# A change to a kernel

A Trainium2 kernel in Tile. Each change is traced through the code before it is run; then its result is given, and at the end why.

## The inputs

From the reference program:

~~~python
D_MODEL = 2048
BATCH = 1
SEQ = 512
DEPTH = 2
N_MIXERS = 2
N_FOX = (DEPTH + 1) // 2
N_RWKV = DEPTH // 2
FOX_HEAD_DIM = 64
FOX_HEADS = D_MODEL // FOX_HEAD_DIM
Q_BLOCK = 128
RWKV_HEAD_DIM = 64
RWKV_HEADS = D_MODEL // RWKV_HEAD_DIM
DECAY_LORA = max(32, int(round(1.8 * math.sqrt(D_MODEL) / 32)) * 32)
ICLR_LORA = max(32, int(round(1.8 * math.sqrt(D_MODEL) / 32)) * 32)
VRES_LORA = max(32, int(round(1.3 * math.sqrt(D_MODEL) / 32)) * 32)
N_SHIFT_MIX = 6
NORM_EPS = 1e-6
LNX_EPS = 64e-5
kernel_name = "fox_rwkv7_interleaved_adaln_trunk"
_drawn_inputs = setup_inputs
def setup_inputs(seed: int = 0) -> dict:
    key = jax.random.key(seed)
    ks = iter(jax.random.split(key, 40))
    D, H = D_MODEL, FOX_HEADS
    def nrm(shape, scale):
        return jax.random.normal(next(ks), shape, jnp.float32) * scale
    def uni(shape, lo, hi):
        return jax.random.uniform(next(ks), shape, jnp.float32, minval=lo, maxval=hi)
    return {
        "x": nrm((BATCH, SEQ, D), 1.0),
        "c": nrm((BATCH, D), 1.0),
        "norm_w": 1.0 + nrm((DEPTH, D), 0.02),
        "w_mod": nrm((DEPTH, D, 3 * D), D ** -0.5),
        "b_mod": nrm((DEPTH, 3 * D), 0.02),
        "fox_w_in": nrm((N_FOX, D, 4 * D + H), D ** -0.5),
        "fox_b_f": uni((N_FOX, H), 1.0, 4.0),
        "fox_q_norm_w": 1.0 + nrm((N_FOX, FOX_HEAD_DIM), 0.02),
        "fox_k_norm_w": 1.0 + nrm((N_FOX, FOX_HEAD_DIM), 0.02),
        "fox_w_out": nrm((N_FOX, D, D), D ** -0.5),
        "rwkv_mu": uni((N_RWKV, N_SHIFT_MIX, D), 0.0, 1.0),
        "rwkv_w_in": nrm((N_RWKV, 4, D, D), D ** -0.5),
        "rwkv_w0": uni((N_RWKV, D), -6.0, -1.0),
        "rwkv_w1": nrm((N_RWKV, D, DECAY_LORA), D ** -0.5),
        "rwkv_w2": nrm((N_RWKV, DECAY_LORA, D), 0.5 * DECAY_LORA ** -0.5),
        "rwkv_a0": nrm((N_RWKV, D), 0.1),
        "rwkv_a1": nrm((N_RWKV, D, ICLR_LORA), D ** -0.5),
        "rwkv_a2": nrm((N_RWKV, ICLR_LORA, D), 0.5 * ICLR_LORA ** -0.5),
        "rwkv_v0": nrm((N_RWKV, D), 0.1),
        "rwkv_v1": nrm((N_RWKV, D, VRES_LORA), D ** -0.5),
        "rwkv_v2": nrm((N_RWKV, VRES_LORA, D), 0.5 * VRES_LORA ** -0.5),
        "rwkv_k_k": 0.85 + nrm((N_RWKV, D), 0.02),
        "rwkv_k_a": 1.0 + nrm((N_RWKV, D), 0.02),
        "rwkv_r_k": nrm((N_RWKV, RWKV_HEADS, RWKV_HEAD_DIM), 0.1),
        "rwkv_lnx_w": 1.0 + nrm((N_RWKV, D), 0.02),
        "rwkv_lnx_b": nrm((N_RWKV, D), 0.02),
        "rwkv_w_out": nrm((N_RWKV, D, D), D ** -0.5),
    }
def setup_inputs(seed=0):
    import zlib
    import numpy as np
    out = dict(_drawn_inputs(seed))
    spreads = {}
    factors = {'norm_w': 3.114,
     'fox_q_norm_w': 8.0,
     'fox_k_norm_w': 8.0,
     'rwkv_a0': 3.169,
     'rwkv_v0': 2.924,
     'rwkv_lnx_w': 40.631,
     'rwkv_lnx_b': 39.123,
     'rwkv_k_k': 4.902,
     'rwkv_k_a': 2.676}
    for name, (base, spread) in spreads.items():
        noise = np.random.default_rng([zlib.crc32(name.encode()), seed]).standard_normal(out[name].shape)
        drawn = base * np.exp(spread * noise) if base else spread * noise
        out[name] = __import__('jax').numpy.asarray(drawn.astype(out[name].dtype))
    for name, factor in factors.items():
        out[name] = (out[name] * factor).astype(out[name].dtype)
    return out
~~~

## The kernel

This version passes the check below. Parts that the changes do not touch are left out, as marked.

~~~python
from contextlib import ExitStack, contextmanager
from heapq import heappop, heappush
import numpy as np
import concourse.bass as bass
import concourse.tile as tile
from concourse import mybir
from concourse.masks import make_identity
F = mybir.dt.float32
R = mybir.dt.float32r
AF = mybir.ActivationFunctionType
OP = mybir.AluOpType
AX = mybir.AxisListType
PSUM = bass.MemoryType.PSUM
DRAM = bass.MemoryType.DRAM
P = 128
T = 512
D = 2048
KT = D // P
WK = 4
H = 32
DH = 64
C = 64
NCH = T // C
LW, LA_, LV = 96, 96, 64
NS0 = 32 + 6 * P
NS1 = 6 * P
NL = LW + LA_ + LV
EDEC = float(np.exp(-0.5))
LN2 = float(np.log(2.0))
V_NW, V_BM, V_MU = 0, 2, 8
V_W0, V_A0, V_V0, V_KK, V_KA, V_RK, V_LW, V_LB = 14, 15, 16, 17, 18, 19, 20, 21
NV = 22
def wtiles(w):
    n = w.shape[1] // P
    return np.ascontiguousarray(w.reshape(KT, P, n, P).transpose(2, 1, 0, 3))
def lay(x, c, norm_w, w_mod, b_mod, fox_w_in, fox_b_f, fox_q_norm_w, fox_k_norm_w,
# ... lines 37 to 61 left out
    o["qkw"] = ac(np.stack([np.tile(fox_q_norm_w[0], 2), np.tile(fox_k_norm_w[0], 2)], 1))
# ... lines 63 to 65 left out
    def __init__(self, tc, engine):
        self.tc, self.engine, self.on, self.last, self.clock = tc, engine, False, None, None
    def __getattr__(self, name):
        f = getattr(self.engine, name)
        def issue(*a, **k):
            with ExitStack() as s:
                if self.on and self.last is not None:
                    s.enter_context(self.tc.issue_after(self.last.ins))
                self.last = f(*a, **k)
            if self.clock and name in ("matmul", "transpose"):
                o, n = a[0], 1
                for d in o.shape[1:]:
                    n *= d
                self.clock.t += (1 if a[2].dtype == R else 4) * n * o.shape[0] / P / 2400
            return self.last
        return issue
    @contextmanager
    def behind(self):
        on, self.on = self.on, True
        yield
        self.on = on
class Flow:
    def __init__(self):
        self.t, self.n, self.heap = 0, 0, []
    def start(self, at, task):
        self.n += 1
        heappush(self.heap, (at, self.n, task))
    def run(self):
        while self.heap and self.heap[0][0] <= self.t:
            at, _, task = heappop(self.heap)
            d = next(task, None)
            if d is not None:
                self.start(max(at, self.t - 0.8) + d, task)
    def drain(self):
        while self.heap:
            self.t = max(self.t, self.heap[0][0])
            self.run()
def body(ctx, tc, a, out, dbg=None, stop=0):
    nc = tc.nc
    pe, act, dve, pool, sp = (InOrder(tc, e) for e in (nc.tensor, nc.scalar, nc.vector,
                                                       nc.gpsimd, nc.sync))
    dbg = dbg or {}
    cp = ctx.enter_context(tc.tile_pool(name="cp", bufs=1))
    wp = ctx.enter_context(tc.tile_pool(name="wp", bufs=4))
# ... lines 110 to 112 left out
    def act_pool(name, bufs):
        ast.close()
        cur["a"] = ast.enter_context(tc.tile_pool(name=name, bufs=bufs, side="right",
                                                   reuse_waits="tile"))
    pst = ExitStack()
    ctx.callback(pst.close)
    def psum(name, **tags):
        pst.close()
        cur["p"] = pst.enter_context(tc.tile_pool(name=name, bufs=1, space=PSUM,
                                                  reuse_waits="tile"))
        cur["t"] = tags
        assert sum(tags.values()) <= 8
    dr = ctx.enter_context(tc.tile_pool(name="dr", bufs=1, space=DRAM))
    def bank(tag, bufs=None):
        return cur["p"].tile([P, T], F, tag=tag, bufs=cur["t"][tag], name=tag)
    vecs = cp.tile([P, NV, KT], F, name="vecs")
    sp.dma_start(vecs, a["vecs"])
    qkw = cp.tile([P, 2], F, name="qkw")
    sp.dma_start(qkw, a["qkw"])
    bf = cp.tile([32, 1], F, name="bf")
    sp.dma_start(bf, a["bf"])
    ident = cp.tile([P, P], F, name="ident")
    make_identity(nc, ident)
    blk = cp.tile([P, P], F, name="blk")
# ... lines 137 to 139 left out
    onesD = cp.tile([P, P], F, name="onesD")
    pool.memset(onesD, 1.0 / D)
    eps = cp.tile([P, 1], F, name="eps")
    pool.memset(eps, 1e-6)
    one = cp.tile([P, 1], F, name="one")
    pool.memset(one, 1.0)
    qwn = cp.tile([P, 1], F, name="qwn")
    pool.tensor_scalar(qwn, qkw[:, 0:1], DH ** -0.5, None, op0=OP.mult)
    bsc = cp.tile([P, 2, KT], F, name="bsc")
    for l in range(2):
        pool.tensor_scalar(bsc[:, l, :], vecs[:, V_BM + 3 * l + 1, :], 1.0, None, op0=OP.add)
    omu = cp.tile([P, 6, KT], F, name="omu")
    pool.tensor_scalar(omu, vecs[:, V_MU:V_MU + 6, :], -1.0, 1.0, op0=OP.mult, op1=OP.add)
    mraw = cp.tile([P, 6, KT], F, name="mraw")
    shift = cp.tile([P, 2, KT], F, name="shift")
    scale = cp.tile([P, 2, KT], F, name="scale")
    gate = cp.tile([P, 2, KT], F, name="gate")
    lneps = cp.tile([P, 1], F, name="lneps")
    pool.memset(lneps, 64e-5)
    lnb = cp.tile([P, 1], F, name="lnb")
    pool.memset(lnb, 10.0 * LN2)
    center = cp.tile([P, P], F, name="center")
    pool.tensor_tensor(out=center, in0=ident, in1=blk, op=OP.subtract)
    blkr = cp.tile([P, P], R, name="blkr")
    act.activation(blkr, blk, AF.Copy)
    centerr = cp.tile([P, P], R, name="centerr")
    act.activation(centerr, center, AF.Copy)
    vfT = dr.tile([KT, P, T], F, name="vfT")
    x1d = dr.tile([KT, P, T], F, name="x1d")
    qrow = dr.tile([4, H, T], F, name="qrow")
    krow = dr.tile([4, H, T], F, name="krow")
    h1d = dr.tile([KT, P, T + 1], F, name="h1d")
    eId = dr.tile([KT, P, NCH * (C + 1)], F, name="eId")
    atd = dr.tile([KT, P, NCH, C], F, name="atd")
    bkd = dr.tile([KT, P, 2, NCH, C], F, name="bkd")
    qtd = dr.tile([KT, P, NCH, C], F, name="qtd")
    mld = dr.tile([4, P, 32, 32], F, name="mld")
    qld = dr.tile([4, P, 32, 32], F, name="qld")
    kTd = dr.tile([KT, P, T], F, name="kTd")
    ipd = dr.tile([KT, P, T], F, name="ipd")
    aad = dr.tile([KT, P, T], F, name="aad")
    svd = dr.tile([KT, P, T], F, name="svd")
    rTd = dr.tile([KT, P, T], F, name="rTd")
    vvd = dr.tile([KT, P, T], F, name="vvd")
    vtd = dr.tile([KT, T, P], F, name="vtd")
    ypd = dr.tile([KT, P, T], F, name="ypd")
    gd = dr.tile([KT, P, T], F, name="gd")
    def act_hi(hi, src):
        act.activation(hi, src, AF.Copy)
    def split(hi, lo, src):
        act_hi(hi, src)
        dve.tensor_tensor(out=lo, in0=src, in1=hi, op=OP.subtract)
    def new_act(k):
        hi = cur["a"].tile([P, T], R, tag="hi", name="hi")
        lo = cur["a"].tile([P, T], R, tag="lo", name="lo")
        return hi, lo
    def wload(src, nk, m, tag="", pool_=None, bufs=None):
        q = pool_ or wp
        raw = q.tile([P, nk, m], F, tag="raw" + tag, name="raw", bufs=bufs or (3 if q is wp else None))
        sp.dma_start(raw, src)
        hi = q.tile([P, nk, m], R, tag="whi" + tag, name="whi", bufs=bufs)
        lo = q.tile([P, nk, m], R, tag="wlo" + tag, name="wlo", bufs=bufs)
        split(hi, lo, raw)
        return hi, lo
    def mm3(o, w, k, x, first, last, m0=0, m1=P):
        wh, wl = w
        xh, xl = x
        pe.matmul(o, wh[:, k, m0:m1], xh, start=first, stop=False)
        pe.matmul(o, wl[:, k, m0:m1], xh, start=False, stop=False)
        pe.matmul(o, wh[:, k, m0:m1], xl, start=False, stop=last)
    def proj(src, A):
        o = bank("pj")
        for h in range(0, KT, WK):
            w = wload(src[:, h:h + WK, :], WK, P)
            for k in range(WK):
                mm3(o, w, k, A[h + k], h + k == 0, h + k == KT - 1)
        return o
    def mod_unit(mp, cb, l, part, t):
        w = mp.tile([P, D], F, tag="wm", name="wm")
# ... lines 219 to 232 left out
    def silu_c(mp):
        cb = mp.tile([P, D], F, name="cb", bufs=1)
        sp.dma_start(cb, a["c"].broadcast_to([P, D]))
        i = act.activation(cb, cb, AF.Silu)
        return cb, i
    def table(name, after):
        with tc.issue_after(after.ins):
            i = act.preload_act_table_set(name)
        return tc.issue_after(i.ins)
    def mix(q, hp, n, k, to):
        m = q.tile([P, T], F, tag="m", name="m")
        act.activation(m, hp[:, 1:], AF.Copy, scale=omu[:, n, k:k + 1])
        dve.scalar_tensor_tensor(out=m, in0=hp[:, 0:T], scalar=vecs[:, V_MU + n, k:k + 1],
                                 in1=m, op0=OP.mult, op1=OP.add)
        split(to[0], to[1], m)
    def rstd_of(q, src, e, ev, tag, refine=True, bufs=None):
        r = q.tile([P, T], F, tag=tag, name=tag, bufs=bufs)
        act.activation(r, src, AF.Ln, bias=e)
        act.activation(r, r, AF.Exp, scale=-0.5)
        if refine:
            u = q.tile([P, T], F, tag=tag + "u", name=tag + "u", bufs=1)
            dve.scalar_tensor_tensor(out=u, in0=src, scalar=ev, in1=r, op0=OP.add, op1=OP.mult)
            dve.scalar_tensor_tensor(out=u, in0=u, scalar=-0.5, in1=r, op0=OP.mult, op1=OP.mult)
            dve.scalar_tensor_tensor(out=r, in0=u, scalar=1.5, in1=r, op0=OP.add, op1=OP.mult)
        return r
    A = []
    act_pool("ap0", 16)
    psum("ps0", pj=3, ss=1, S=2, tr=1, pv=1)
    with ExitStack() as s0:
        rp = s0.enter_context(tc.tile_pool(name="rp0", bufs=1, reuse_waits="tile"))
        with tc.tile_pool(name="st0", bufs=2, reuse_waits="tile") as q, tc.tile_pool(name="mod0", bufs=2, reuse_waits="tile") as mp:
# ... lines 264 to 267 left out
            for k in range(KT):
                x = rp.tile([P, T], F, tag=f"r{k}", name=f"x{k}")
                sp.dma_start(x, a["xT"][k])
                xs.append(x)
                sq = q.tile([P, T], F, tag="sq", name="sq")
# ... lines 273 to 278 left out
            for k in range(KT):
# ... lines 280 to 282 left out
                xn = q.tile([P, T], F, tag="xn", name="xn")
# ... lines 284 to 290 left out
        og = [rp.tile([P, T], F, tag=f"r{k}", name=f"og{k}") for k in range(KT)]
        def gates(fp, q):
            u = q.tile([32, T], F, tag="u", name="u", bufs=1)
            act.activation(u, fp[0:32], AF.Identity, bias=bf)
            e = q.tile([32, T], F, tag="e", name="e", bufs=1)
# ... lines 296 to 298 left out
            lf = q.tile([32, T], F, tag="lf", name="lf", bufs=1)
            dve.scalar_tensor_tensor(out=lf, in0=u, scalar=0.0, in1=e, op0=OP.min,
                                     op1=OP.subtract)
            on = q.tile([32, T], F, tag="on", name="on", bufs=1)
            pool.memset(on, 1.0)
            cum = q.tile([32, T], F, tag="cum", name="cum", bufs=1)
            dve.tensor_tensor_scan(out=cum, data0=on, data1=lf, initial=0.0, op0=OP.mult,
                                   op1=OP.add)
            for sg, row, r0 in ((1.0, qrow, 2), (-1.0, krow, 0)):
                hr = q.tile([32, T], R, tag=f"cr{r0}", name="cr", bufs=1)
                hi = q.tile([32, T], F, tag=f"ch{r0}", name="ch", bufs=1)
                lo = q.tile([32, T], F, tag=f"cl{r0}", name="cl", bufs=1)
# ... lines 311 to 318 left out
        with tc.tile_pool(name="fg", bufs=1, reuse_waits="tile") as q:
            gates(st[0], q)
        with tc.tile_pool(name="at", bufs=2, reuse_waits="tile") as q:
            cmask = q.tile([P, T], F, name="cmask", bufs=1)
# ... lines 323 to 325 left out
            def means(o, x, tag):
                h = q.tile([P, T], R, tag=tag + "h", name="h", bufs=1)
                l = q.tile([P, T], R, tag=tag + "l", name="l", bufs=1)
                split(h, l, x)
                pe.matmul(o, blkr, h, start=True, stop=False)
                pe.matmul(o, blkr, l, start=False, stop=True)
            def qknorm(o, wcol):
                sq = q.tile([P, T], F, tag="sq", name="sq", bufs=1)
                act.activation(sq, o, AF.Square)
                ss = bank("ss")
                means(ss, sq, "sq")
                r = rstd_of(q, ss, eps, 1e-6, "rs", bufs=1)
                t = q.tile([P, T], F, tag="t", name="t")
                dve.scalar_tensor_tensor(out=t, in0=o, scalar=wcol, in1=r, op0=OP.mult,
                                         op1=OP.mult)
                return t
            HS = (slice(0, 64), slice(64, 128))
            def heads(oq, ok, j):
# ... lines 344 to 346 left out
                qs, ks = (q.tile([68, 2, T], R, tag=n + "2", name=n + "2") for n in "qk")
                pool.dma_start(qs[64:68], qrow[:, 2 * j:2 * j + 2, :])
                pool.dma_start(ks[64:68], krow[:, 2 * j:2 * j + 2, :])
                for h in range(2):
                    s, t = HS[h], HS[1 - h]
                    q1, k1 = (q.tile([P, T], R, tag=f"{n}1{h}", name=n + "1") for n in "qk")
# ... lines 353 to 361 left out
            def values(o, j):
                vT = q.tile([P, T], F, tag="vT", name="vT", bufs=1)
                act.activation(vT, o, AF.Copy)
                sp.dma_start(vfT[j], vT)
                tr = bank("tr")
                for i in range(4):
                    pe.transpose(tr[:, i * P:(i + 1) * P], vT[:, i * P:(i + 1) * P], ident)
                v = q.tile([P, 4, P], F, tag="vt", name="vt")
                dve.tensor_copy(v, tr.rearrange("p (i c) -> p i c", i=4))
                return v
            def attend(j, qk, v):
                pT = []
                for h in range(2):
                    pr = q.tile([P, 10 * P], F, tag="pr", name="pr")
                    off = [0, 1, 3, 6]
                    for i in range(4):
                        n = P * (i + 1)
                        S = bank("S")
# ... lines 380 to 383 left out
                        Sm = q.tile([P, T], F, tag="Sm", name="Sm")
                        mx = q.tile([P, 3], F, tag="mx", name="mx", bufs=4)
# ... lines 386 to 393 left out
                        rc = q.tile([P, 1], F, tag="rc", name="rc", bufs=4)
# ... lines 395 to 397 left out
                    for b in range(4):
# ... lines 399 to 403 left out
                        t = q.tile([P, m], F, tag=f"pT{h}{b}", name="pT", bufs=1)
# ... lines 405 to 427 left out
        r1 = s0.enter_context(tc.tile_pool(name="r1", bufs=1))
        with tc.tile_pool(name="oz", bufs=2, reuse_waits="tile") as q, tc.tile_pool(name="mod1", bufs=2, reuse_waits="tile") as mp:
            cb, _ = silu_c(mp)
            for j in range(KT):
# ... lines 432 to 434 left out
                z = q.tile([P, T], F, tag="z", name="z")
                act.activation(z, o, AF.Silu)
                dve.tensor_tensor(out=og[j], in0=og[j], in1=z, op=OP.mult)
            G = []
# ... lines 439 to 441 left out
            acc = q.tile([P, T], F, name="acc", bufs=1)
            for j in range(KT):
                mod_unit(mp, cb, 1, 0, j)
                mod_unit(mp, cb, 1, 2, j)
                xr = q.tile([P, T], F, tag="xr", name="xr")
                sp.dma_start(xr, a["xT"][j])
                o = proj(a["wo0"][j], G)
                x = rp.tile([P, T], F, tag=f"r{j}", name=f"x1{j}")
# ... lines 450 to 457 left out
                else:
                    sq = q.tile([P, T], F, tag="sq", name="sq")
# ... lines 460 to 468 left out
        A = []
        ks = [bank(t) for t in ("pj", "pj", "x", "x", "S", "S")]
        with tc.tile_pool(name="st1", bufs=2, reuse_waits="tile") as q:
            for k in range(KT):
                xn = q.tile([P, T], F, tag="xn", name="xn")
                dve.tensor_tensor(out=xn, in0=x1[k], in1=rstd1, op=OP.mult)
                hp = q.tile([P, T + 1], F, tag="hp", name="hp")
# ... lines 476 to 484 left out
    def col(v, j):
        return vecs[:, v, j:j + 1]
    def load(q, src, tag, shape=(P, T), bufs=None):
        t = q.tile(list(shape), F, tag=tag, name=tag, bufs=bufs)
        sp.dma_start(t, src)
        return t
    def c3(t):
        return t.rearrange("p (c t) -> p c t", c=NCH)
    fl = Flow()
    NK = KT - len(ks)
    UV = NK * KT
    UR = UV + KT * KT
    UZ = UR + KT * KT
    UO = UZ + KT * KT
    UE = UO + KT * KT
    mq = ctx.enter_context(tc.tile_pool(name="mq", bufs=2, reuse_waits="tile"))
    pools = ExitStack()
    ctx.callback(pools.close)
    q = pools.enter_context(tc.tile_pool(name="kq", bufs=2, reuse_waits="tile"))
    rmask = q.tile([P, NCH, C], F, name="rmask", bufs=1)
# ... lines 505 to 508 left out
    LEAD = 6
    ends, ups, vd, qd, rd, yd, zd = (set() for _ in range(7))
    def until(i):
        while i not in ends:
            yield 0.2
    free = {"m": 3, "eN": 1, "bk": 1, "B": 1, "gab": 12, "qt": 5}
    def means(q, o, w, x, th, tl):
        hi = q.tile([P, T], R, tag=th, name="mhi")
        lo = q.tile([P, T], R, tag=tl, name="mlo")
        act_hi(hi, x)
        yield 0.6
        dve.tensor_tensor(out=lo, in0=x, in1=hi, op=OP.subtract)
        yield 1
        ss = bank(o)
        pe.matmul(ss, w, hi, start=True, stop=False)
        pe.matmul(ss, w, lo, start=False, stop=True)
        return ss
    def take(tag):
        while not free[tag]:
            yield 0.2
        free[tag] -= 1
    def mixed(n, to, k):
# ... lines 531 to 536 left out
        m = mq.tile([P, T], F, tag="m", name="m", bufs=3)
# ... lines 538 to 547 left out
    def keep(j, o):
        t = mq.tile([P, T], F, tag="z", name="kt")
        act.activation(t, o, AF.Copy)
        yield 1.5
        sp.dma_start(kTd[j], t)
    lspan = ((0, LW), (LW, LW + LA_), (LW + LA_, NL))
    lb, la = [], []
    def lora_k(q, k):
# ... lines 556 to 560 left out
        wh = q.tile([P, 1, NL], R, tag="whl", name="whl")
        wl = q.tile([P, 1, NL], R, tag="wll", name="wll")
        act_hi(wh[:, 0], raw)
        ns = (1, 4, 3)
        ms = [q.tile([P, T], F, tag=f"m{n}", name="m", bufs=1) for n in ns]
        ts = [tuple(q.tile([P, T], R, tag=f"m{x}{n}", name="m" + x) for x in "hl") for n in ns]
# ... lines 567 to 587 left out
    def lora_act(q):
        for o, (m0, m1), fn, nm in zip(lb, lspan, (AF.Tanh, AF.Copy, AF.Copy), "wav"):
            t = q.tile([m1 - m0, T], F, tag="t", name="t", bufs=1)
            act.activation(t, o[0:m1 - m0], fn)
            h = q.tile([m1 - m0, T], R, tag=nm + "h", name=nm + "h", bufs=1)
            l = q.tile([m1 - m0, T], R, tag=nm + "l", name=nm + "l", bufs=1)
            split(h, l, t)
            la.append((h, l))
    def lora_up(q, j, n):
# ... lines 597 to 599 left out
        wh = q.tile([rows, P], R, tag="w2h", name="w2h", bufs=6)
        wl = q.tile([rows, P], R, tag="w2l", name="w2l", bufs=6)
# ... lines 602 to 611 left out
        t = q.tile([P, T], F, tag="sig", name="sig", bufs=3)
        yield 0.7
        i = act.activation(t, o, AF.Sigmoid, bias=col(v, j))
        if n == 0:
            yield 0.8
            ip = q.tile([P, T], F, tag="ip", name="ip")
# ... lines 618 to 625 left out
    def values(j, o):
        sv = load(vq, svd[j], "sv", bufs=1)
        vv = load(vq, vfT[j], "vf")
# ... lines 629 to 636 left out
        tr = bank("y")
# ... lines 638 to 640 left out
        vt = vq.tile([P, 4, P], F, tag="vt", name="vt", bufs=1)
# ... lines 642 to 646 left out
    def keys(q, j):
# ... lines 648 to 651 left out
        sq = q.tile([P, T], F, tag="sq", name="sq")
        act.activation(sq, kt, AF.Square, scale=col(V_KK, j))
        eI = eIs[0]
# ... lines 655 to 658 left out
        t = q.tile([P, T], F, tag="t", name="t")
# ... lines 660 to 664 left out
        eN = q.tile([P, NCH, C], F, tag="eN", name="eN")
        act.activation(eN, c3(ip), AF.Exp, scale=EDEC)
        yield 2
        kk = q.tile([P, NCH, C], F, tag="kk", name="kk")
        dve.scalar_tensor_tensor(out=kk, in0=c3(kt), scalar=col(V_KK, j), in1=c3(t),
                                 op0=OP.mult, op1=OP.mult)
        at = q.tile([P, NCH, C], F, tag="at", name="at", bufs=2)
# ... lines 672 to 676 left out
        bk = q.tile([P, 2, NCH, C], F, tag="bk", name="bk")
# ... lines 678 to 692 left out
        gab = q.tile([P, 2, 4, C], F, tag="gab", name="gab", bufs=12)
# ... lines 694 to 720 left out
    def invert(q, grp):
        m = q.tile([P, 32, 32], F, tag="lane", name="lane")
        pool.dma_start(m, mld[grp])
        for s in range(1, 31):
            n = 31 - s
            t = q.tile([P, s, n], F, tag="lt", name="lt")
# ... lines 727 to 731 left out
        pool.affine_select(out=m, in_=m, pattern=[[-1, 32], [1, 32]],
                           compare_op=OP.is_ge, fill=0.0, base=-1, channel_multiplier=0)
# ... lines 734 to 736 left out
    def inverse(q, j):
        yield from take("qt")
        gab = gabs.pop(j)
        qt = q.tile([P, NCH, C], F, tag="qt", name="qt", bufs=5)
        ga = gab.rearrange("p h c t -> p (h c) t")
        RS = (slice(0, 32), slice(32, 64)), (slice(64, 96), slice(96, 128))
# ... lines 743 to 751 left out
        t11 = q.tile([P, NCH, 32], F, tag="t11", name="t11", bufs=2)
# ... lines 753 to 757 left out
        us = q.tile([P, NCH, 32], F, tag="us", name="us", bufs=2)
# ... lines 759 to 782 left out
        qd.add(j)
        free["qt"] += 1
    HS = (slice(0, 64), slice(64, 128))
    OS = (slice(64, 128), slice(0, 64))
    QP, GP, staged = [], [], {}
    def stage(q, j):
        L = [q.tile([P, NCH, 2, C], F, tag=f"L{h}", name=f"L{h}", bufs=2) for h in range(2)]
        SV = [q.tile([P, NCH, C], F, tag=f"SV{h}", name=f"SV{h}", bufs=2)
              for h in range(2)]
        qp, gp = QP[j % 2], GP[j % 2]
        bk = q.tile([P, NCH, 2, C], F, tag="bk", name="bk", bufs=2)
        eI = q.tile([P, NCH, C + 1], F, tag="eI", name="eI", bufs=2)
        sp.dma_start(eI.rearrange("p c t -> p (c t)"), eId[j])
        rt = load(q, rTd[j], "rt", bufs=2)
        for i in range(2):
            sp.dma_start(bk[0:64, :, i, :], bkd[j][0:64, i])
            sp.dma_start(bk[64:128, :, i, :], bkd[j][64:128, 1 - i])
        vv = load(q, vvd[j], "vv", bufs=1)
        for h in range(2):
            s, t = HS[h], OS[h]
            sp.dma_start(L[h][s, :, 0, :], atd[j][s])
            sp.dma_start(SV[h][t], vtd[j][:, s].rearrange("(c t) d -> t c d", c=NCH))
            pool.memset(SV[h][s, 0, :], 0.0)
            sp.dma_start(qp[h][s], qtd[j][s])
        yield 9
        dec = q.tile([P, NCH], F, tag="dec", name="dec", bufs=2)
        pool.tensor_copy(dec, eI[:, :, C])
        rv = c3(rt)
        prk = q.tile([P, NCH, C], F, tag="sq", name="prk", bufs=2)
        for h in range(2):
            s = HS[h]
            dve.tensor_tensor(out=L[h][s, :, 1, :], in0=rv[s], in1=eI[s, :, 1:], op=OP.mult)
            dve.scalar_tensor_tensor(out=prk[s], in0=L[h][s, :, 1, :],
                                     scalar=vecs[s, V_RK, j:j + 1],
                                     in1=bk[s, :, 1 - h, :], op0=OP.mult, op1=OP.mult)
            yield 0.7
        yield 1.5
        yield from take("B")
        bo = yield from means(q, "S", blkr, prk.rearrange("p c t -> p (c t)"), "mh", "ml")
        free["B"] += 1
        yield 0.7
        bv = q.tile([P, T], F, tag="bv", name="bv", bufs=2)
        dve.scalar_tensor_tensor(out=bv, in0=bo, scalar=float(DH), in1=vv, op0=OP.mult,
                                 op1=OP.mult)
        yield 0.6
        for cc in range(2):
            for h in range(2):
                s, t = HS[h], OS[h]
                g = bank("S")
                for c in range(4):
                    pe.matmul(g[:, c * P:(c + 1) * P],
                              bk[s, 4 * cc + c].rearrange("p a t -> p (a t)"),
                              L[h][s, 4 * cc + c].rearrange("p a t -> p (a t)"),
                              start=True, stop=True)
                yield 0.6
                g3 = g.rearrange("p (c n) -> p c n", c=4)
                Lm = L[h][t, 4 * cc:4 * cc + 4]
                act.activation(Lm.rearrange("p c a t -> p c (a t)"), g3[t], AF.Copy)
                Gm = gp[h][s, 4 * cc:4 * cc + 4]
                act.activation(Gm, g3[s, :, C:], AF.Copy)
                pool.affine_select(out=Lm, in_=Lm, pattern=[[0, 4], [1, 2], [1, C]],
                                   compare_op=OP.is_ge, fill=0.0, base=-1,
                                   channel_multiplier=-1)
                pool.affine_select(out=Gm, in_=Gm, pattern=[[0, 4], [1, C]],
                                   compare_op=OP.is_ge, fill=0.0, base=0,
                                   channel_multiplier=-1)
                yield 0.9
        for i in range(2):
            pool.tensor_tensor(out=bk[:, :, i, :], in0=bk[:, :, i, :],
                               in1=eI[:, :, C:C + 1].broadcast_to([P, NCH, C]), op=OP.mult)
        yield 4.5
        tok = []
        for h in range(2):
            s = HS[h]
            tr = bank("S")
            for c in range(NCH):
                pe.transpose(tr[:, c * C:(c + 1) * C],
                             bk[s, c].rearrange("p a t -> p (a t)"), ident[s, s])
            t = q.tile([P, NCH, C], F, tag=f"tok{h}", name="tok", bufs=2)
            yield 0.6
            act.activation(t, c3(tr), AF.Copy)
            tok.append(t)
            yield 0.6
        staged[j] = L, SV, qp, gp, dec, bv, tok
    def chain(q, j):
        L, SV, qp, gp, dec, bv, tok = staged.pop(j)
        y = bank("y")
        for c in range(NCH):
            last = c == NCH - 1
            x = bank("x")
            for h in range(2):
                pe.matmul(x[HS[h], 0:C], L[h][:, c, 0, :], SV[h][:, c, :],
                          start=True, stop=True, skip_group_check=True)
            xs = q.tile([P, C], F, tag="xs", name="xs", bufs=3)
            dve.tensor_copy(xs, x[:, 0:C])
            for h in range(2):
                s = HS[h]
                pe.matmul(y[s, c * C:(c + 1) * C], SV[h][:, c, :], L[h][:, c, 1, :],
                          start=True, stop=False, skip_group_check=True)
                if not last:
                    pool.tensor_scalar(SV[h][s, c + 1, :], SV[h][s, c, :], dec[s, c:c + 1],
                                       1.0, op0=OP.mult, op1=OP.mult)
            yield HOP
            for h in range(2):
                pe.matmul(x[HS[h], C:2 * C], qp[h][:, c, :], xs, start=True, stop=True,
                          skip_group_check=True)
            for h in range(2):
                dve.tensor_copy(SV[h][HS[h], c, :], x[HS[h], C:2 * C])
            yield HOP
            if not last:
                for h in range(2):
                    pe.matmul(x[HS[h], 2 * C:3 * C], tok[h][:, c, :], SV[h][:, c, :],
                              start=True, stop=True, skip_group_check=True)
                for h in range(2):
                    s = HS[h]
                    dve.tensor_tensor(out=SV[h][s, c + 1, :], in0=SV[h][s, c + 1, :],
                                      in1=x[s, 2 * C:3 * C], op=OP.add)
            for h in range(2):
                pe.matmul(y[HS[h], c * C:(c + 1) * C], SV[h][:, c, :], gp[h][:, c, :],
                          start=False, stop=True, skip_group_check=True)
            if not last:
                yield HOP
        ys = q.tile([P, T], F, tag="ys", name="ys")
        act.activation(ys, y, AF.Copy)
        if "y" in dbg:
            sp.dma_start(dbg["y"][j], ys)
        yield 1.5
        yield from take("B")
        d = yield from means(q, "S", centerr, ys, "mh", "ml")
        dc = q.tile([P, T], F, tag="ys", name="dc")
        sq = q.tile([P, T], F, tag="sq", name="sq", bufs=2)
# ... lines 914 to 929 left out
    def recept(j, o):
        yield from until(NK + KT + j)
        t = mq.tile([P, T], F, tag="z", name="r")
        act.activation(t, o, AF.Copy)
        yield 1.5
        sp.dma_start(rTd[j], t)
        rd.add(j)
    def gated(j, o):
        yield from until(NK + 2 * KT + j)
        z = mq.tile([P, T], F, tag="z", name="z")
        act.activation(z, o, AF.Silu)
        while j not in yd:
# ... lines 942 to 954 left out
    def halve(k, g):
        G.append(new_act(k))
        act_hi(G[k][0], g)
        yield 0.6
        dve.tensor_tensor(out=G[k][1], in0=g, in1=G[k][0], op=OP.subtract)
        ready.add((id(G), k))
    def gated_act(k):
        while k not in zd:
            yield 0.2
        g = load(mq, gd[k], "hp", bufs=5)
        yield 3
        yield from halve(k, g)
    def output(j, o):
        x = load(mq, x1d[j], "m", bufs=3)
        yield from until(NK + 3 * KT + j)
        dve.scalar_tensor_tensor(out=x, in0=o, scalar=gate[:, 1, j:j + 1], in1=x,
                                 op0=OP.mult, op1=OP.add)
        sp.dma_start(out[j], x)
    def kept(j, o):
        yield from until(j - KT + NK)
        yield from keep(j, o)
    HOP, PAIR = 1.1, 27.2
    INV, KEY = 50, 9.8
    def side(q):
        nonlocal vq
        for j, o in enumerate(ks):
            fl.start(0, keep(j, o))
        for k in range(KT):
            fl.start(fl.t, lora_k(q, k))
            yield 4.4
        while len(lb) < 4:
            yield 0.2
        yield 0.5
        lora_act(q)
        yield 2
        for j in range(KT):
            for n in range(3):
                fl.start(fl.t, lora_up(q, j, n))
                yield 0.95
        while len(ups) < 3 * KT:
            yield 0.2
        pools.close()
        kp = pools.enter_context(tc.tile_pool(name="kp", bufs=1, reuse_waits="tile"))
        vq = pools.enter_context(tc.tile_pool(name="vp", bufs=2, reuse_waits="tile"))
        eIs.append(kp.tile([P, NCH, C + 1], F, name="eI"))
        pool.memset(eIs[0][:, :, 0:1], 1.0)
        for j in range(KT):
            if "v" in dbg:
                print("keys", j, fl.t, len(ends))
            fl.start(fl.t, keys(kp, j))
            yield KEY
        while len(vd) < KT or len(qd) < KT or not rd:
            yield 0.2
        pools.close()
        rk = pools.enter_context(tc.tile_pool(name="rk", bufs=1, reuse_waits="tile"))
        for i in range(2):
            QP.append([rk.tile([P, NCH, C], F, name=f"QP{i}{h}") for h in range(2)])
            GP.append([rk.tile([P, NCH, C], F, name=f"GP{i}{h}") for h in range(2)])
            for h in range(2):
                pool.memset(QP[i][h][OS[h]], 0.0)
                pool.memset(GP[i][h][OS[h]], 0.0)
        fl.start(fl.t, stage(rk, 0))
        for j in range(KT):
            while j not in staged:
                yield 0.2
            t = fl.t
            if "v" in dbg:
                print("chain", j, t, len(ends))
            fl.start(t, chain(rk, j))
            if j < KT - 1:
                fl.start(t + 0.3, stage(rk, j + 1))
            yield PAIR
    vq = None
    fl.start(0, side(q))
    Av, Ar, Az, G = [], [], [], []
    ready = {(id(A), k) for k in range(KT)}
    at = [[] for _ in range(UE)]
# ... lines 1032 to 1036 left out
    tiles = [(a["wk1"][j], A, kept, j) for j in range(KT - NK, KT)]
# ... lines 1038 to 1043 left out
    def fetch(i):
        raw = wp.tile([P, WK, P], F, tag="raw", name="raw", bufs=3)
        sp.dma_start(raw, parts[i])
        yield 5
        while ws and max(ws) < i - 1:
            yield 0.2
        hi = wp.tile([P, WK, P], R, tag="whi", name="whi")
        lo = wp.tile([P, WK, P], R, tag="wlo", name="wlo")
        act_hi(hi, raw)
        yield 1
        dve.tensor_tensor(out=lo, in0=raw, in1=hi, op=OP.subtract)
        ws[i] = hi, lo
# ... lines 1056 to 1059 left out
        e.on = True
# ... lines 1061 to 1076 left out
def build(nc, arrays, dbg=(), stop=0):
    a = {k: nc.dram_tensor("in_" + k, v.shape, mybir.dt.from_np(v.dtype),
                           kind="ExternalInput").ap() for k, v in arrays.items()}
    out = nc.dram_tensor("out_0_dram", (KT, P, T), F, kind="ExternalOutput").ap()
    d = {k: nc.dram_tensor("dbg_" + k, s, F, kind="ExternalOutput").ap() for k, s in dbg}
    with tile.TileContext(nc) as tc, ExitStack() as ctx:
        body(ctx, tc, a, out, d, stop)
    return out
def kernel(**inputs):
    import concourse.bacc as bacc
    from concourse.bass_utils import run_bass_kernel_spmd
    arrays = lay(**{k: np.asarray(v) for k, v in inputs.items()})
    nc = bacc.Bacc("TRN2", target_bir_lowering=False, num_devices=1)
    build(nc, arrays)
    r = run_bass_kernel_spmd(nc, [{"in_" + k: v for k, v in arrays.items()}], core_ids=[0])
    o = r.results[0]["out_0_dram"]
    return np.ascontiguousarray(o.reshape(D, T).T)[None]
~~~

## The check

Each version is built for the chip and then run in the instruction-level simulator with its race detector on. The run must end, and the outputs must be finite and agree with the reference within bounds. A version can fail by a data race, a semaphore race, a deadlock, NaN or inf, wrong values, a read of memory that it has not written, or a refusal by the build. The simulator fills memory that was never written with NaN and refuses most reads of bytes that still belong to an earlier tile. Tile gives a tile its slot at its first write; tiles of one tag take their slots in the order in which the code first writes them, while other ready work may be reordered; a deadlock over slots is found when the kernel is built.

## Change 1, to the kernel above

~~~diff
--- before.py
+++ after.py
@@ -511,7 +511,7 @@
     def until(i):
         while i not in ends:
             yield 0.2
-    free = {"m": 3, "eN": 1, "bk": 1, "B": 1, "gab": 12, "qt": 5}
+    free = {"m": 3, "eN": 1, "bk": 1, "B": 1, "gab": 12, "qt": 5, "half": 4, "prk": 1}
     def means(q, o, w, x, th, tl):
         hi = q.tile([P, T], R, tag=th, name="mhi")
         lo = q.tile([P, T], R, tag=tl, name="mlo")
@@ -785,128 +785,152 @@
     HS = (slice(0, 64), slice(64, 128))
     OS = (slice(64, 128), slice(0, 64))
     QP, GP, staged = [], [], {}
+    HC = NCH // 2
     def stage(q, j):
-        L = [q.tile([P, NCH, 2, C], F, tag=f"L{h}", name=f"L{h}", bufs=2) for h in range(2)]
-        SV = [q.tile([P, NCH, C], F, tag=f"SV{h}", name=f"SV{h}", bufs=2)
-              for h in range(2)]
-        qp, gp = QP[j % 2], GP[j % 2]
-        bk = q.tile([P, NCH, 2, C], F, tag="bk", name="bk", bufs=2)
         eI = q.tile([P, NCH, C + 1], F, tag="eI", name="eI", bufs=2)
         sp.dma_start(eI.rearrange("p c t -> p (c t)"), eId[j])
         rt = load(q, rTd[j], "rt", bufs=2)
+        bk = q.tile([P, NCH, 2, C], F, tag="bk", name="bk", bufs=2)
         for i in range(2):
             sp.dma_start(bk[0:64, :, i, :], bkd[j][0:64, i])
             sp.dma_start(bk[64:128, :, i, :], bkd[j][64:128, 1 - i])
+        dec = q.tile([P, NCH], F, tag="dec", name="dec", bufs=3)
+        yield from take("prk")
         vv = load(q, vvd[j], "vv", bufs=1)
+        prk = q.tile([P, NCH, C], F, tag="prk", name="prk", bufs=1)
+        rv = c3(rt)
+        for cc in range(2):
+            yield from take("half")
+            cs = slice(HC * cc, HC * cc + HC)
+            L, SV = ([q.tile([P, HC] + w, F, tag=f"{n}{h}", name=f"{n}{h}", bufs=4)
+                      for h in range(2)] for n, w in (("L", [2, C]), ("SV", [C])))
+            qp, gp = QP[(2 * j + cc) % 4], GP[(2 * j + cc) % 4]
+            for h in range(2):
+                s, t = HS[h], OS[h]
+                sp.dma_start(L[h][s, :, 0, :], atd[j][s, cs])
+                sp.dma_start(SV[h][t], vtd[j].rearrange("(c t) d -> t c d", c=NCH)[:, cs, s])
+                if cc == 0:
+                    pool.memset(SV[h][s, 0, :], 0.0)
+                sp.dma_start(qp[h][s], qtd[j][s, cs])
+            fl.start(fl.t, stage_half(q, j, cc, L, SV, qp, gp, bk, eI, rv, dec, prk, vv))
+            yield 3
+    def stage_half(q, j, cc, L, SV, qp, gp, bk, eI, rv, dec, prk, vv):
+        cs = slice(HC * cc, HC * cc + HC)
+        yield 5
+        if cc == 0:
+            yield 2
+            pool.tensor_copy(dec, eI[:, :, C])
+        for h in range(2):
+            s = HS[h]
+            dve.tensor_tensor(out=L[h][s, :, 1, :], in0=rv[s, cs], in1=eI[s, cs, 1:],
+                              op=OP.mult)
+            dve.scalar_tensor_tensor(out=prk[s, cs], in0=L[h][s, :, 1, :],
+                                     scalar=vecs[s, V_RK, j:j + 1],
+                                     in1=bk[s, cs, 1 - h, :], op0=OP.mult, op1=OP.mult)
+            yield 0.5
+        yield 0.7
         for h in range(2):
             s, t = HS[h], OS[h]
-            sp.dma_start(L[h][s, :, 0, :], atd[j][s])
-            sp.dma_start(SV[h][t], vtd[j][:, s].rearrange("(c t) d -> t c d", c=NCH))
-            pool.memset(SV[h][s, 0, :], 0.0)
-            sp.dma_start(qp[h][s], qtd[j][s])
-        yield 9
-        dec = q.tile([P, NCH], F, tag="dec", name="dec", bufs=2)
-        pool.tensor_copy(dec, eI[:, :, C])
-        rv = c3(rt)
-        prk = q.tile([P, NCH, C], F, tag="sq", name="prk", bufs=2)
+            g = bank("S")
+            for c in range(HC):
+                pe.matmul(g[:, c * P:(c + 1) * P],
+                          bk[s, HC * cc + c].rearrange("p a t -> p (a t)"),
+                          L[h][s, c].rearrange("p a t -> p (a t)"), start=True, stop=True)
+            yield 0.7
+            g3 = g.rearrange("p (c n) -> p c n", c=HC)
+            act.activation(L[h][t].rearrange("p c a t -> p c (a t)"), g3[t], AF.Copy)
+            act.activation(gp[h][s], g3[s, :, C:], AF.Copy)
+            pool.affine_select(out=L[h][t], in_=L[h][t], pattern=[[0, HC], [1, 2], [1, C]],
+                               compare_op=OP.is_ge, fill=0.0, base=-1,
+                               channel_multiplier=-1)
+            pool.affine_select(out=gp[h][s], in_=gp[h][s], pattern=[[0, HC], [1, C]],
+                               compare_op=OP.is_ge, fill=0.0, base=0,
+                               channel_multiplier=-1)
+            yield 0.9
+        pool.tensor_tensor(out=bk[:, cs], in0=bk[:, cs],
+                           in1=eI[:, cs, C:C + 1].unsqueeze(2).broadcast_to([P, HC, 2, C]),
+                           op=OP.mult)
+        yield 4
+        tr = bank("S")
         for h in range(2):
             s = HS[h]
-            dve.tensor_tensor(out=L[h][s, :, 1, :], in0=rv[s], in1=eI[s, :, 1:], op=OP.mult)
-            dve.scalar_tensor_tensor(out=prk[s], in0=L[h][s, :, 1, :],
-                                     scalar=vecs[s, V_RK, j:j + 1],
-                                     in1=bk[s, :, 1 - h, :], op0=OP.mult, op1=OP.mult)
-            yield 0.7
-        yield 1.5
+            for c in range(HC):
+                pe.transpose(tr[:, (HC * h + c) * C:(HC * h + c + 1) * C],
+                             bk[s, HC * cc + c].rearrange("p a t -> p (a t)"), ident[s, s])
+        yield 0.6
+        tok = q.tile([P, 2, HC, C], F, tag="tok", name="tok", bufs=4)
+        act.activation(tok.rearrange("p h c t -> p (h c) t"), c3(tr), AF.Copy)
+        staged[j, cc] = L, SV, qp, gp, dec, tok
+        if cc == 0:
+            return
         yield from take("B")
         bo = yield from means(q, "S", blkr, prk.rearrange("p c t -> p (c t)"), "mh", "ml")
         free["B"] += 1
         yield 0.7
-        bv = q.tile([P, T], F, tag="bv", name="bv", bufs=2)
+        bv = q.tile([P, T], F, tag="bv", name="bv", bufs=3)
         dve.scalar_tensor_tensor(out=bv, in0=bo, scalar=float(DH), in1=vv, op0=OP.mult,
                                  op1=OP.mult)
-        yield 0.6
-        for cc in range(2):
-            for h in range(2):
-                s, t = HS[h], OS[h]
-                g = bank("S")
-                for c in range(4):
-                    pe.matmul(g[:, c * P:(c + 1) * P],
-                              bk[s, 4 * cc + c].rearrange("p a t -> p (a t)"),
-                              L[h][s, 4 * cc + c].rearrange("p a t -> p (a t)"),
-                              start=True, stop=True)
-                yield 0.6
-                g3 = g.rearrange("p (c n) -> p c n", c=4)
-                Lm = L[h][t, 4 * cc:4 * cc + 4]
-                act.activation(Lm.rearrange("p c a t -> p c (a t)"), g3[t], AF.Copy)
-                Gm = gp[h][s, 4 * cc:4 * cc + 4]
-                act.activation(Gm, g3[s, :, C:], AF.Copy)
-                pool.affine_select(out=Lm, in_=Lm, pattern=[[0, 4], [1, 2], [1, C]],
-                                   compare_op=OP.is_ge, fill=0.0, base=-1,
-                                   channel_multiplier=-1)
-                pool.affine_select(out=Gm, in_=Gm, pattern=[[0, 4], [1, C]],
-                                   compare_op=OP.is_ge, fill=0.0, base=0,
-                                   channel_multiplier=-1)
-                yield 0.9
-        for i in range(2):
-            pool.tensor_tensor(out=bk[:, :, i, :], in0=bk[:, :, i, :],
-                               in1=eI[:, :, C:C + 1].broadcast_to([P, NCH, C]), op=OP.mult)
-        yield 4.5
-        tok = []
-        for h in range(2):
-            s = HS[h]
-            tr = bank("S")
-            for c in range(NCH):
-                pe.transpose(tr[:, c * C:(c + 1) * C],
-                             bk[s, c].rearrange("p a t -> p (a t)"), ident[s, s])
-            t = q.tile([P, NCH, C], F, tag=f"tok{h}", name="tok", bufs=2)
-            yield 0.6
-            act.activation(t, c3(tr), AF.Copy)
-            tok.append(t)
-            yield 0.6
-        staged[j] = L, SV, qp, gp, dec, bv, tok
+        free["prk"] += 1
+        staged[j] = bv
+    active = set()
+    def hop():
+        return HOP if len(active) > 1 else HOP / 2
     def chain(q, j):
-        L, SV, qp, gp, dec, bv, tok = staged.pop(j)
+        active.add(j)
         y = bank("y")
         for c in range(NCH):
             last = c == NCH - 1
+            i, n = c % HC, (c + 1) % HC
+            if i == 0:
+                L, SV, qp, gp, dec, tok = staged.pop((j, c // HC))
+                nSV = SV
+            if c == HC - 1:
+                while (j, 1) not in staged:
+                    yield 0.2
+                nSV = staged[j, 1][1]
             x = bank("x")
             for h in range(2):
-                pe.matmul(x[HS[h], 0:C], L[h][:, c, 0, :], SV[h][:, c, :],
+                pe.matmul(x[HS[h], 0:C], L[h][:, i, 0, :], SV[h][:, i, :],
                           start=True, stop=True, skip_group_check=True)
-            xs = q.tile([P, C], F, tag="xs", name="xs", bufs=3)
+            xs = q.tile([P, C], F, tag="xs", name="xs", bufs=4)
             dve.tensor_copy(xs, x[:, 0:C])
             for h in range(2):
                 s = HS[h]
-                pe.matmul(y[s, c * C:(c + 1) * C], SV[h][:, c, :], L[h][:, c, 1, :],
+                pe.matmul(y[s, c * C:(c + 1) * C], SV[h][:, i, :], L[h][:, i, 1, :],
                           start=True, stop=False, skip_group_check=True)
                 if not last:
-                    pool.tensor_scalar(SV[h][s, c + 1, :], SV[h][s, c, :], dec[s, c:c + 1],
+                    pool.tensor_scalar(nSV[h][s, n, :], SV[h][s, i, :], dec[s, c:c + 1],
                                        1.0, op0=OP.mult, op1=OP.mult)
-            yield HOP
+            yield hop()
             for h in range(2):
-                pe.matmul(x[HS[h], C:2 * C], qp[h][:, c, :], xs, start=True, stop=True,
+                pe.matmul(x[HS[h], C:2 * C], qp[h][:, i, :], xs, start=True, stop=True,
                           skip_group_check=True)
             for h in range(2):
-                dve.tensor_copy(SV[h][HS[h], c, :], x[HS[h], C:2 * C])
-            yield HOP
+                dve.tensor_copy(SV[h][HS[h], i, :], x[HS[h], C:2 * C])
+            yield hop()
             if not last:
                 for h in range(2):
-                    pe.matmul(x[HS[h], 2 * C:3 * C], tok[h][:, c, :], SV[h][:, c, :],
+                    pe.matmul(x[HS[h], 2 * C:3 * C], tok[:, h, i, :], SV[h][:, i, :],
                               start=True, stop=True, skip_group_check=True)
                 for h in range(2):
                     s = HS[h]
-                    dve.tensor_tensor(out=SV[h][s, c + 1, :], in0=SV[h][s, c + 1, :],
+                    dve.tensor_tensor(out=nSV[h][s, n, :], in0=nSV[h][s, n, :],
                                       in1=x[s, 2 * C:3 * C], op=OP.add)
             for h in range(2):
-                pe.matmul(y[HS[h], c * C:(c + 1) * C], SV[h][:, c, :], gp[h][:, c, :],
+                pe.matmul(y[HS[h], c * C:(c + 1) * C], SV[h][:, i, :], gp[h][:, i, :],
                           start=False, stop=True, skip_group_check=True)
+            if i == HC - 1:
+                free["half"] += 1
             if not last:
-                yield HOP
+                yield hop()
+        active.remove(j)
         ys = q.tile([P, T], F, tag="ys", name="ys")
         act.activation(ys, y, AF.Copy)
         if "y" in dbg:
             sp.dma_start(dbg["y"][j], ys)
-        yield 1.5
+        while j not in staged:
+            yield 0.2
+        bv = staged.pop(j)
         yield from take("B")
         d = yield from means(q, "S", centerr, ys, "mh", "ml")
         dc = q.tile([P, T], F, tag="ys", name="dc")
@@ -973,7 +997,7 @@
     def kept(j, o):
         yield from until(j - KT + NK)
         yield from keep(j, o)
-    HOP, PAIR = 1.1, 27.2
+    HOP = 2.25
     INV, KEY = 50, 9.8
     def side(q):
         nonlocal vq
@@ -1007,23 +1031,27 @@
             yield 0.2
         pools.close()
         rk = pools.enter_context(tc.tile_pool(name="rk", bufs=1, reuse_waits="tile"))
-        for i in range(2):
-            QP.append([rk.tile([P, NCH, C], F, name=f"QP{i}{h}") for h in range(2)])
-            GP.append([rk.tile([P, NCH, C], F, name=f"GP{i}{h}") for h in range(2)])
+        for i in range(4):
+            QP.append([rk.tile([P, HC, C], F, name=f"QP{i}{h}") for h in range(2)])
+            GP.append([rk.tile([P, HC, C], F, name=f"GP{i}{h}") for h in range(2)])
             for h in range(2):
                 pool.memset(QP[i][h][OS[h]], 0.0)
                 pool.memset(GP[i][h][OS[h]], 0.0)
-        fl.start(fl.t, stage(rk, 0))
+        def stages():
+            for j in range(KT):
+                while j not in rd:
+                    yield 0.2
+                yield from stage(rk, j)
+        fl.start(fl.t, stages())
         for j in range(KT):
-            while j not in staged:
+            while (j, 0) not in staged:
                 yield 0.2
-            t = fl.t
+            while len(active) > 1:
+                yield 0.2
             if "v" in dbg:
-                print("chain", j, t, len(ends))
-            fl.start(t, chain(rk, j))
-            if j < KT - 1:
-                fl.start(t + 0.3, stage(rk, j + 1))
-            yield PAIR
+                print("chain", j, fl.t, len(ends))
+            fl.start(fl.t, chain(rk, j))
+            yield 12 * HOP if j else 6 * HOP
     vq = None
     fl.start(0, side(q))
     Av, Ar, Az, G = [], [], [], []
~~~

### Trace

**Step 1. The hunks in order.**
- `free` gains `"half": 4, "prk": 1`. These are Python counters at trace time, not semaphores.
- `stage` becomes a loader. It fills eI, rt, bk and vv once per j. Per half it fills L and SV (tags `L0`, `L1`, `SV0`, `SV1`, bufs 4) and `QP[(2 * j + cc) % 4]`.
- `stage_half` holds the arithmetic: `prk`, the four-chunk `g` products, the masks, the scaling of `bk[:, cs]`, and the transposes. `tok` is now one tile `[P, 2, HC, C]`, filled from a single `tr = bank("S")`.
- `chain` indexes by half, carries state through `nSV`, paces by `hop()`, and waits for `bv` at the end.
- `side` makes four QP/GP sets, starts `stages()`, and lets two chains be active.

**Step 2. Loader slices.** With HC = 4, `atd[j][s, cs]` is [64, 4, 64] into `L[h][s, :, 0, :]`. `qtd[j][s, cs]` is [64, 4, 64] into `qp[h][s]`. `vtd[j].rearrange("(c t) d -> t c d", c=NCH)[:, cs, s]` is [64, 4, 64] into `SV[h][t]`. Shapes and partitions match. The source rows exist: `side` waits for `vd` and `qd`, and `stages` adds `while j not in rd`.

**Step 3. Are eI, rt and bk (bufs 2) rewritten too early?** For j = 2, `stage(2)` begins only after `stage(1)` has passed `take("prk")`. That needs `free["prk"] += 1` at the end of `stage_half(0, cc=1)`, after its last use of bk and eI. The cc=0 half starts about 3 earlier and ends without the extra `means`, so its accesses are issued by then too. `vv` and `prk` (bufs 1) are first written after the same take. The full read of `prk` by `means` sits only in cc=1, after both halves wrote it. These slots close.

**Step 4. Half slots and the modulo sets.** Half number k = 2j + cc takes a token; the first four (0,0), (0,1), (1,0), (1,1) use sets 0 to 3. Half (2,0) needs one release, and set 0 must be the one given up. `free["half"] += 1` comes after the last y matmul of the half, so every read of L, SV, qp, gp and tok is already issued.

Could (j+1, 0) release before (j, 1)? A chain releases after 11 hops and after 23. Chain j+1 starts no sooner than `12 * HOP` after chain j (6 when j = 0, with half hops then). On bare numbers that is nearly a tie, so staging time must be added. Half (0,0) is staged near 16.5. `prk` returns near 20, so (1,0) is staged near 37, when chain 0 has done about 18 half hops. Chain 0 then finishes near 48, while chain 1 first releases near 62. A middle chain has 19 or more hops done when its successor starts. The order holds by a margin of over ten microseconds.

**Step 5. Unwritten SV.** Only cc=0 runs `pool.memset(SV[h][s, 0, :], 0.0)`. Who writes slot 0 of the second half? At c = 3, i = 3 and n = 0, the chain waits for `(j, 1)`, sets `nSV = staged[j, 1][1]`, and `pool.tensor_scalar(nSV[h][s, n, :], ...)` writes it. The add follows before c = 4 reads it. At c = 7, `if not last` skips both. No unwritten bytes are read. dec is written in cc=0 before `(j, 0)` is staged, and three buffers cover the four half tokens.

**Step 6. New operands.** `eI[:, cs, C:C + 1].unsqueeze(2).broadcast_to([P, HC, 2, C])` matches `bk[:, cs]` at [128, 4, 2, 64] in SBUF on GpSimd. The masks keep their patterns with 4 chunks. Both VectorE inputs start on the same partition slice `s`. The scaling touches only this half's chunks, after this half's `g` matmuls.

**Step 7. PSUM held by two chains.** Each chain holds a `y` bank throughout; two chains need two. The `psum` call that sets the `y` count is left out. The list `ks` uses two each of pj, x and S, which leaves room for two within eight, but no printed line proves it. Each chain reuses x after its own chunk is read.

**Step 8. SBUF growth.** L, SV, QP, GP and tok keep their totals: 16, 8, 8, 8 and 8 KiB. The extra is 2 KiB for prk's own tag, 2 KiB for a third bv, and about 300 bytes for dec and xs. The total cannot be formed because the act pools are left out.

**Step 9. The merged transpose bank.** The removed code had `for h in range(2): s = HS[h]; tr = bank("S")`, so each h had its own bank. The new code has `tr = bank("S")` before the h loop, then
`pe.transpose(tr[:, (HC * h + c) * C:(HC * h + c + 1) * C], bk[s, HC * cc + c]..., ident[s, s])`.
For h = 0 the operands sit on SBUF partitions 0 to 63; for h = 1, on 64 to 127. Those are K = 64 operations in row tiles 0 and 64. Each output is [128, 64], covering all four quadrants. Columns 0 to 255 belong to h = 0 and 256 to 511 to h = 1. All lie in one 2 KiB bank.

Does anything order the fourth transpose (h = 0, c = 3) before the fifth (h = 1, c = 0)? Both are TensorE instructions with no yield, reader or wait between them. The Trainium skill's TensorE page says matmuls on distinct row groups run concurrently, starting about 4 ns apart, although they start and complete in program order. Its PSUM page says different row tiles may not access one PSUM bank at the same time, that software must synchronise them, and that disjoint columns do not help. Tile's same-bank serialisation gives two TensorE instructions queue order only, which is enough except across row tiles. Row tiles are exactly what differs here.

Does other printed code share the pattern? `g = bank("S")` stays inside its h loop, one bank per row tile. The x and y matmuls contract all 128 partitions and differ only by column tile, which is allowed. So `tr` is the only printed bank newly written from two row tiles.

**Step 10. The tail.** `ys` has one slot for both ys and dc. Chain ends are about 25 apart by step 4, and `B` guards `mh` and `ml`. Lines 914 to 929 are left out, so the tail length cannot be checked.

**Step 11. Weighing.** Slots, tokens, shapes and initial values close. The `y` count and the SBUF total stay open but give no positive sign of failure. The single `tr` bank is met in the first `stage_half`, before any chain, on every schedule: two neighbouring transposes from row tiles 0 and 64 write one bank in the same quadrants with nothing but queue order between them. The forecast is a PSUM bank conflict, with doubt over whether the check treats the pair as concurrent.

Verdict before the run: it fails with a data race (chance of passing: 37 in 100).

### Result

The version failed with a data race.

~~~text
PsumBankConflict: PSUM bank conflict (core 0): PE WRITE(S_17139) and the earlier PE WRITE(S_17139) both use PSUM bank 4, partitions 0-31, and nothing orders them: the earlier instruction is PE instruction #7470 and engine PE is only synchronized with PE instructions through #7441. PSUM collision: two Tensor Engine matmuls from different row tiles (stationary operands at SBUF partitions 0 and 64, tiling mode 64x128) write the same PSUM bank quadrant (partitions 0-127 and 0-127) without ordering. The PE array runs different row tiles of one tiling mode concurrently; on trn2 this is NRT error 1004 (PSUM_COLLISION) at 4 or more fp32 columns per matmul and silently wrong sums at 1-2 columns.
Prior Instruction I-17143 :  PE Matmult out=[dt.float32@S_17139_set+192:[[512, 128], [1, 64]]] in=[dt.float32@ident_69_set:[[128, 64], [1, 64]], dt.float32@bk_16943_set+384:[[1024, 64], [1, 128]]] start_tensor_calc=True stop_tensor_calc=True is_transpose=True tile_size=(64, 128) tile_position=(0, 0) 
Current Instruction I-17144 :  PE Matmult out=[dt.float32@S_17139_set+256:[[512, 128], [1, 64]]] in=[dt.float32@ident_69_set+8256:[[128, 64], [1, 64]], dt.float32@bk_16943_set+65536:[[1024, 64], [1, 128]]] start_tensor_calc=True stop_tensor_calc=True is_transpose=True tile_size=(64, 128) tile_position=(64, 0) 
~~~

## Trying a fix

Step 9 found this: instructions #7470 (`S_17139_set+192`, position (0, 0)) and the next (`S_17139_set+256`, position (64, 0)) are its fourth and fifth transposes, in PSUM bank 4. Each `h` needs its own bank; the merged `tok` tile can stay.

~~~diff
--- before.py
+++ after.py
@@ -852,13 +852,14 @@
                            op=OP.mult)
         yield 4
-        tr = bank("S")
+        tok = q.tile([P, 2, HC, C], F, tag="tok", name="tok", bufs=4)
         for h in range(2):
             s = HS[h]
+            tr = bank("S")
             for c in range(HC):
-                pe.transpose(tr[:, (HC * h + c) * C:(HC * h + c + 1) * C],
+                pe.transpose(tr[:, c * C:(c + 1) * C],
                              bk[s, HC * cc + c].rearrange("p a t -> p (a t)"), ident[s, s])
-        yield 0.6
-        tok = q.tile([P, 2, HC, C], F, tag="tok", name="tok", bufs=4)
-        act.activation(tok.rearrange("p h c t -> p (h c) t"), c3(tr), AF.Copy)
+            yield 0.6
+            act.activation(tok[:, h], tr[:, 0:HC * C].rearrange("p (c t) -> p c t", c=HC),
+                           AF.Copy)
         staged[j, cc] = L, SV, qp, gp, dec, tok
         if cc == 0:
~~~

Each `tr` is written from one row tile, and reuse of its slot waits for the ScalarE read. Only 256 written columns are copied, and `tok` keeps its shape and order. The patch adds one `S` bank use and a 0.6 yield per half, with no SBUF. Interleaved halves could meet a slot deadlock, and the token order or unseen chain tail could hide another fault; the margin in step 4 makes those less likely. Chance of passing: 82 in 100.

The patched version passed the check.

The pass confirms the cause. The patch cures the fault: the eight transposes stay, and each row tile's four get a bank of their own. One `tr` bank and one copy per half are given up, while the shared `tok` tile and the split into halves stay. "Each `h` needs its own bank" is too strong, since a real wait between the heads would also order them. The patched version was not run on a chip.

## Why change 1 failed

The deciding rule is in the message and in the Trainium skill's PSUM page: different row tiles of one tiling mode may not write one bank and quadrant unsynchronised, and disjoint columns do not help. Queue order, all that Tile gives two TensorE instructions, is not enough across row tiles. Before the change, `tr = bank("S")` inside the head loop kept the row tiles apart. A chip would be harmed: at 64 columns the message gives error 1004 (not run on a chip).

The trace in hindsight. Step 9 decided it, down to the pair. One step is false. Step 4 says "chain 1 first releases near 62" and gives a margin of over ten. That counts 11 full hops from 37, but chain 0 leaves `active` near 48 and chain 2 starts no sooner than `12 * HOP`, which is 27, after chain 1, so `hop()` gives half hops in between. Chain 1 has about 5 hops done at 48, and 6 half hops of 1.125 put its first release near 55. The order still holds, by about 7. Step 10's gap of about 25 stands: chain 1 has about 19 hops done near 64, and its last 4 full hops end near 73. Step 4's times leave out waits on other tasks and are estimates. Step 7's `y` count and step 8's SBUF total rested on left-out lines; the patched version, with the same PSUM tags and the same `tok` tile, settles both.

To carry over. When a change packs PE outputs into one PSUM bank, compare the start partitions of the operands of every matmul or transpose writing it: different row tiles of one tiling mode that write the same quadrant of a bank need separate banks, or a wait or an explicit drain between them, even for disjoint columns.
